# A change to a kernel

A Trainium2 kernel in raw Bass. Each change is traced through the code before it is run; then its result is given, and at the end why.

## The inputs

From the reference program:

~~~python
D_MODEL = 1024
BATCH = 1
SEQ = 256
DEPTH = 1
HEAD_DIM = 64
POOL_WIDTH = D_MODEL // 4
POOL_WINDOWS = (2, 4, 8, 16)
POOL_GROUPS = len(POOL_WINDOWS)
POOL_GROUP_DIM = POOL_WIDTH // POOL_GROUPS
ATTN_WIDTH = D_MODEL - POOL_WIDTH
ATTN_HEADS = ATTN_WIDTH // HEAD_DIM
DILATION_CFG = ((128, 1), (512, 4), (2048, 16))
N_DIL = len(DILATION_CFG)
HEADS_PER_DIL = ATTN_HEADS // N_DIL
ATTN_OUT_WIDTH = HEADS_PER_DIL * HEAD_DIM
IN_PROJ_WIDTH = POOL_WIDTH + 3 * ATTN_WIDTH
OUT_PROJ_WIDTH = POOL_WIDTH + ATTN_OUT_WIDTH
ROT_DIM = HEAD_DIM // 4
ROPE_THETA = 500000.0
D_FF = 11 * D_MODEL // 4
CONV_WIDTH = 3
BLOCK = 128
NORM_EPS = 1e-6
N_MOD = 6
DEPTH_2 = 2
ROPE_THETA_2 = 10000.0
Q_BLOCK = 128
A_HEADS = 8
A_HEAD_DIM = 64
IDX_HEADS = 8
IDX_DIM = 64
DSA_TOPK_MAX = 256
B_HEADS = 8
B_HEAD_DIM = 64
MOBA_BLOCK = 256
MOBA_TOPK = 3
MOBA_Q_CHUNK = 16
EVEN_IN_COLS = int(sum(EVEN_COLS))
EVEN_SPLITS = tuple(int(c) for c in np.cumsum(EVEN_COLS)[:-1])
C_HEADS = 16
def setup_inputs(seed=0):
    out = dict(first_inputs(seed))
    for name, value in second_inputs(seed + 1).items():
        if name != "x":
            out[name + "_2"] = value
    return out
def setup_inputs(seed=0):
    import zlib
    import numpy as np
    out = dict(_drawn_inputs(seed))
    spreads = {}
    factors = {'b_pool': 3.189,
     'conv_b': 4.742,
     'attn_norm_2': 3.709,
     'ffn_norm_2': 8.0,
     'final_norm_2': 2.838,
     'mla_q_norm_2': 8.0,
     'mla_kv_norm_2': 8.0,
     'peer_w_q_2': 3.669,
     'peer_sub_keys_2': 3.68,
     'peer_u_2': 4.106,
     'peer_v_2': 3.675}
    for name, (base, spread) in spreads.items():
        noise = np.random.default_rng([zlib.crc32(name.encode()), seed]).standard_normal(out[name].shape)
        drawn = base * np.exp(spread * noise) if base else spread * noise
        out[name] = __import__('jax').numpy.asarray(drawn.astype(out[name].dtype))
    for name, factor in factors.items():
        out[name] = (out[name] * factor).astype(out[name].dtype)
    return out
~~~

## The kernel

This version passes the check below. Parts that the changes do not touch are left out, as marked.

~~~python
import numpy as np
import concourse.bass as bass
from concourse import mybir
from contextlib import ExitStack
F32 = mybir.dt.float32
U32 = mybir.dt.uint32
I32 = mybir.dt.int32
ALU = mybir.AluOpType
ACT = mybir.ActivationFunctionType
AX = mybir.AxisListType
D = 1024
NEG = -1.0e30
# ... lines 13 to 15 left out
NG = 16
# ... lines 17 to 21 left out
PROJ = {
    "win": (D, [(512 * i, 512) for i in range(5)]),
    "hyi": (D, [(0, 512), (512, 128), (640, 512), (1152, 72), (1224, 512), (1736, 512), (2248, 512)]),
    "hyo": (D, [(0, 512), (512, 512)]),
    "mli": (D, [(0, 512), (512, 512), (1024, 32)]),
    "muq": (768, [(512 * i, 512) for i in range(3)]),
    "mkv": (256, [(512 * i, 512) for i in range(4)]),
    "mlo": (D, [(0, 512), (512, 512)]),
    "wq": (D, [(512 * i, 512) for i in range(4)]),
}
HELD = {("down", 0, 0): 0, ("down", 0, 4): 2, ("down", 0, 8): 6, ("down", 0, 12): 8, ("down", 0, 16): 10,
# ... lines 33 to 39 stand in the diff
    def put(*step):
        steps.append(step)
    def ada():
        for i in range(4, 12):
# ... lines 44 to 54 left out
            elif i in (5, 6):
                put("finish", i - 1)
            yield
    def projection(name, tiles):
        K, cols = PROJ[name[0]]
        for c in range(len(cols)):
            now = tiles[:1] if (name[0], c) == ("win", 4) else tiles
            for k0 in range(0, K // 128, 4):
                for t in now:
                    put("mm", name, tiles, c, k0, t)
                    yield 0.85 * min(4, K // 128 - k0)
            for t in now:
                put("evac", name, c, t)
    def attention(name, units, cost, beside={}):
        for u in range(units + 2):
            if u < units:
                put("score", name, u)
            for step in beside.get(u, ()):
                put(*step)
# ... lines 74 to 101 left out
    for t in range(2):
        next(win)
        put("wT", 1, t)
    put("angles")
    for n, _ in enumerate(win, 1):
        if n % 2 == 0 and n < 17:
            next(mods)
# ... lines 109 to 113 left out
    for n, _ in enumerate(attention(("a1",), 8, 1.0, beside)):
# ... lines 115 to 120 left out
    for step in (("out", 0), ("sq", "y0"), ("norm", "y0"), ("add", "y0"), ("out", 1), ("sq", "f0"), ("norm", "f0"),
                 ("sq", "y1"), ("mod", "f0"), ("norm", "y1"), ("add", "y1")):
# ... lines 123 to 148 left out
    later = down_later()
    for _ in range(14):
        next(later)
    def out_projection(name, t, l):
        for n, units in enumerate(projection(name, (t,)), 1):
# ... lines 154 to 156 left out
    def hybrid(t):
# ... lines 158 to 169 left out
        put("index", t)
# ... lines 171 to 198 left out
    def choose(t, l):
        def pick(g):
            for part, units in enumerate((3.0, 3.0, 2.5, 2.5, 2.5, 2.5, 0.5)):
                put("pick", t, l, g, part)
                yield units
        picking = iter(())
        for g in range(4):
            for k0 in (0, 4):
                put("mm", ("wq", t, l), (t,), g, k0, t)
                yield 3.4
                if (g, k0) == (0, 0):
                    put("sq", f"c{t}{l}")
                    put("xT", t, l, 1)
                    put("keys", t, l, 0)
                    yield 2.0
                for _, units in zip(range(4), picking):
                    yield units
            put("qturn", t, l, g)
            if g == 0:
                put("norm", f"c{t}{l}")
                for part in (1, 2, 3):
                    put("keys", t, l, part)
                yield 3.0
            picking = pick(g)
        if (t, l) == (0, 0):
            yield from picking
        else:
            left.append(picking)
# ... lines 227 to 244 stand in the diff
            steps.extend(experts[at[0]])
            at[0] += 1
    def together(until, total, *slow):
        first, spent = at[0], 0.0
        for gen in slow:
            for units in gen:
                spent += units or 1.0
                upto(min(until, first + int((until - first) * spent / total)))
        upto(until)
# ... lines 254 to 265 stand in the diff
    while ("pick", 0, 0, 0, 6) not in steps:
        next(c00)
    put("norm", "g1")
    put("add", "g1")
    together(16 + 32 * 7, PACE[0], c00, hybrid(1), choose(1, 0))
    together(16 + 32 * 8, 16.0, left.pop())
# ... lines 272 to 278 stand in the diff
    put("sq", "fin1")
    put("norm", "fin1")
    return steps
class Lane:
    def __init__(self, eng):
        self.e, self.met = eng, {}
    def wait_ge(self, sem, n):
        if self.met.get(id(sem), 0) < n:
            self.met[id(sem)] = n
            self.e.wait_ge(sem, n)
def program(nc, a, out):
    ctx = ExitStack()
    with ctx:
        def sb(name, cols, dt=F32):
            return ctx.enter_context(nc.sbuf_tensor(name, [128, cols], dt))
        def sem(name):
            return ctx.enter_context(nc.semaphore(name))
        PS = ctx.enter_context(nc.psum_tensor("PS", [128, 4096], F32))
        consts = sb("consts", C_END)
        xs = sb("xs", 2 * D)
        hs = sb("hs", 2 * D)
        hTs = sb("hTs", 8 * 256)
        gains = sb("gains", 3 * D)
# ... lines 302 to 304 left out
        gring = sb("gring", NG * D)
# ... lines 306 to 309 left out
        sel_g = sb("sel_g", 2 * 128)
        acts = sb("acts", 2 * 128)
        ipos = sb("ipos", 4, I32)
        full = [sem(f"full{i}") for i in range(NB)]
        emptied = [sem(f"emptied{i}") for i in range(NB)]
        w_landed = [sem(f"w_landed{i}") for i in range(NW + len(HELD))]
        late_down = sem("late_down")
        halves = sem("halves")
        row_landed = [sem(f"row_landed{i}") for i in range(NG)]
        l_first, l_brow, l_cols, l_x, l_gain0, l_bias1, l_gains, l_tabs, l_pool, l_gains2 = (
            sem(n) for n in ("l_first", "l_brow", "l_cols", "l_x", "l_gain0", "l_bias1", "l_gains", "l_tabs", "l_pool", "l_gains2"))
        stored = sem("stored")
        w_read = sem("w_read")
        vec, ada_read, ms_done, h_ready, x_ready, roped, top_ready, angle, gains_free, ones_ready = (
            sem(n) for n in ("vec", "ada_read", "ms_done", "h_ready", "x_ready", "roped", "top_ready", "angle",
                             "gains_free", "ones_ready"))
        gate_in, chosen, dotted, weighted, y_added, row_added = (
            sem(n) for n in ("gate_in", "chosen", "dotted", "weighted", "y_added", "row_added"))
        sq_done, rt_done, exp_done, silu_exp, sin_done, ffn_act, gate_exp, act_done, diag_ready = (
# ... lines 329 to 334 stand in the diff
        held = sem("held")
        ident = consts[:, C_ID:C_ID + 128]
        def mask(g, t):
            return consts[:, C_MASK + 256 * g + 128 * (1 - t):C_MASK + 256 * g + 256]
# ... lines 339 to 341 left out
        x = [xs[:, D * t:D * (t + 1)] for t in range(2)]
        h = [hs[:, D * t:D * (t + 1)] for t in range(2)]
        hT = hTs[:, :].rearrange("p (k s) -> p k s", k=8)
        late = [gains[:, D * i:D * (i + 1)] for i in range(3)]
# ... lines 346 to 349 left out
        hbank, vbank = PS[:, 1024:2048], PS[:, 2048:3072]
        ybank = [PS[:, 512 * i:512 * (i + 1)] for i in (6, 7)]
        slot = [wring[:, 2048 * i:2048 * (i + 1)].rearrange("p (k n) -> p k n", n=512) for i in range(NW)]
        slot += [gring[:, D * i:D * i + (1024 if key[2] == 20 else 2048)].rearrange("p (k n) -> p k n", n=512)
                 for key, i in HELD.items()]
        row = [gring[:, D * i:D * (i + 1)] for i in range(NG)]
        gain = late + [gring[:, 13 * D:14 * D]]
# ... lines 357 to 365 left out
        mod = gring[:, 0:6 * D]
        sh_m, sc_m, gt_m, sh_f, sc_f, gt_f = (mod[:, D * i:D * (i + 1)] for i in range(6))
        poolB = gring[:, 6 * D:8 * D].rearrange("p (s g t) -> p s g t", s=2, g=4)
        bp = gring[:, 8 * D:8 * D + 512]
        wp = gring[0:64, 8 * D + 512:8 * D + 768].rearrange("p (g c) -> p g c", g=4)
        accs = [gring[:, 12 * D + 512 * i:12 * D + 512 * i + 512] for i in range(2)]
# ... lines 372 to 390 left out
        kf = work[:, 4608:6144].rearrange("p (h w) -> p h w", w=96)
        mkT = keep[:, 0:4096].rearrange("p (b s) -> p b s", b=16)
        mv = keep[:, 4096:6144].rearrange("p (t c) -> p t c", t=2)
        mqT = hTs[0:96, :].rearrange("p (b s) -> p b s", b=16)
# ... lines 395 to 402 stand in the diff
        norm_n = {s[1]: n for s, n in counted(("xnorm", "norm")).items() if s[0] == "norm"}
        h_n = {s[1]: n for n, s in enumerate((s for s in steps if s[0] == "mod" or (
            s[0] == "norm" and (s[1][0] in "hcm" or s[1][:3] == "fin"))), 1)}
        x_n = {s[1]: n for s, n in counted(("add",)).items()}
# ... lines 407 to 414 stand in the diff
        first_sum, last_sum, last_add = set(), set(), {}
        for tile in ((0, 0), (0, 1), (1, 0), (1, 1)):
            sums = [key for key in sum_n if key[0:2] == tile]
            first_sum.add(sums[0])
# ... lines 419 to 424 stand in the diff
        for s in steps:
            if s[0] == "evac" and (s[1][0], s[2]) == ("win", 3) or s[0] == "mrope" or (
                    s[0] == "evac" and s[1][0] == "hyi" and s[2] < 6):
                roped_n[s] = len(roped_n) + 1
        loads = []
        for s in steps:
            if s[0] == "ada":
                loads.append((s, 1))
            elif s[0] == "mm" and s[5] == s[2][0]:
                loads.append((("mm", s[1], s[3], s[4]), 1))
            elif s[0] == "keys" and s[3] == 0:
                loads.append((s[0:3], 1))
            elif s[0] == "wout":
                loads += [(("wout", c, 0), 1) for c in range(2)]
            elif s[0] == "up" and (s[1], s[2]) != (0, 1):
                loads += [(("up", s[1], g), 2) for g in range(2)]
            elif s[0] == "down" and s[1] == 0 and s[3] % 4 == 0:
                loads.append((("down", s[2], s[3]), 1))
        w_at, w_before, tally = {}, {}, [0] * NW
        for n, key in enumerate(HELD):
            w_at[key] = (NW + n, 16)
        ringed = [load for load in loads if load[0] not in HELD]
        for n, (key, parts) in enumerate(ringed):
# ... lines 448 to 451 left out
        ada_n = {(i, g): 2 * n + g + 1 for n, i in enumerate(ADA) for g in range(2)}
        w_free = {s: (ada_read, ada_n[s[1:]]) for s, _ in loads if s[0] == "ada" and s[1] >= 4}
# ... lines 454 to 466 left out
        def unit(name, u):
            if name[0] == "a1":
                t, hh = u // 4, u % 4
                segs = []
                for g in range(3):
                    hd = 4 * g + hh
                    r = 64 * (hd % 2)
                    segs.append((qkT[r:r + 64, hd // 2, 128 * t:128 * t + 128], qkT[r:r + 64, 6 + hd // 2, :],
# ... lines 475 to 477 left out
            if name[0] == "ml":
                ob = work[:, 3072:4096]
                return t, [(mqT[:, u, :], mkT[0:96, u, :], lambda kt: mv[:, kt, 64 * u:64 * u + 64],
                            mask(3, t))], float(np.float32(96 ** -0.5)), ob[:, 64 * u:64 * u + 64]
# ... lines 482 to 502 left out
        def tensor_engine(eng):
# ... lines 504 to 517 left out
            def ready(key):
                b, n, _ = use[key]
# ... lines 520 to 536 left out
            def ada(i, g):
# ... lines 538 to 544 left out
                b, n_full, _ = use[("total", i)]
                s, landed = w_at[("ada", i, g)]
                pe.wait_ge(w_landed[s], landed)
# ... lines 548 to 551 left out
            def total(i):
                if i >= 4:
                    take(("total", i), "vec")
                b, _, _ = use[("total", i)]
# ... lines 556 to 596 left out
            def mm(name, tiles, c, k0, t):
# ... lines 598 to 605 left out
                b, n_full, _ = use[("mm", name, c, t)]
                ps = PS[:, 512 * b:512 * b + n]
                key = ("mm", name, c, k0)
                s, landed = w_at[key]
                pe.wait_ge(w_landed[s], landed)
# ... lines 611 to 644 left out
            def score(name, u):
                t, segs, _, _ = unit(name, u)
# ... lines 647 to 663 left out
            def value(name, u):
                t, segs, _, _ = unit(name, u)
# ... lines 666 to 684 left out
            def apart(key, lhs, kt, groups, banks):
                for t in range(2):
                    for c in groups:
                        b, ps = take((*key, t, c))
                        for k in range(kt):
                            load = ("wout", c, 0)
                            s, landed = w_at[load]
                            pe.wait_ge(w_landed[s], landed)
# ... lines 693 to 699 left out
            def down(t, c, k):
# ... lines 701 to 706 left out
                s, landed = w_at[load]
                pe.wait_ge(w_landed[s], landed)
                first, last = (0, 21) if t == 0 or c == 0 else (8, 7)
# ... lines 710 to 720 left out
            def up(ch, half):
                if half or ch == 0:
                    if half == 0 or ch:
                        take(("ug", ch), "vec")
                        take(("uv", ch), "vec")
                c0, n = ((0, 128) if half == 0 else (128, 128)) if ch == 0 else (0, 256)
                if ch == 0:
                    for _, i0 in h_groups(f"f{half}"):
                        ready(("hT", f"f{half}", i0))
                for key, off in ((("ug", ch), 0), (("uv", ch), 256)):
                    b, n_full, _ = use[key]
                    for j in range(2):
                        for k in range(8):
                            s, landed = w_at[("up", ch, k // 4)]
                            pe.wait_ge(w_landed[s], landed)
# ... lines 736 to 747 left out
            def index(t):
# ... lines 749 to 753 left out
                for g in range(8):
                    r = 64 * (g % 2)
                    b, ps = take(("index", t, g), "act")
# ... lines 757 to 770 left out
            def keys(t, l, part):
                s, landed = w_at[("keys", t, l)]
                pe.wait_ge(w_landed[s], landed)
# ... lines 774 to 778 left out
                if part == 3:
                    w_free[("keys", t, l)] = (full[b], use[("ky", t, l, 12)][1])
            def qturn(t, l, g):
# ... lines 782 to 785 left out
                b, ps = take(("pick", t, l, g), "vec")
                for j in range(4):
                    ins = pe.e.matmul(ps[:, 128 * j:128 * j + 128], cqT[:, 4 * g + j, :], kyT[:, 4 * g + j, :],
                                      start=True, stop=True)
                ins.then_inc(full[b], 1)
            def expert(l, t, hd, j):
# ... lines 792 to 808 stand in the diff
                    "qturn": qturn, "v": expert}
            for s in steps:
                if s[0] in does:
                    does[s[0]](*s[1:])
        def emptying(lane, me, copy):
            def arrived(key):
                b, n, _ = use[key]
# ... lines 816 to 820 left out
            def there(key):
                b, n, _ = use[key]
                lane.wait_ge(emptied[b], n)
            def turned(key, n, dst, before=None):
                for i0 in range(0, n, 4):
                    if use[(*key, i0)][2] == me:
                        if before:
                            before()
# ... lines 829 to 832 left out
            def hturn(name, *_):
# ... lines 834 to 864 left out
            def attturn(name, u):
                pt, back = unit_bufs(name, u)[2:]
                ptv = pt.rearrange("p (b q) -> p b q", q=128)
                def before():
                    if u >= back:
                        arrived(("value", name, u - back))
                turned(("pt", name, u), unit_blocks(name, u), lambda i0, n: ptv[:, i0:i0 + n, :], before)
# ... lines 872 to 905 left out
        def scalar_engine(eng):
# ... lines 907 to 910 left out
            def start():
                s = small[:, 448:480]
                there("c")
                ac.e.activation(s[:, 0:8], cT8, ACT.Exp, scale=-1.0).then_inc(silu_exp, 1)
# ... lines 915 to 921 left out
            def rows_ready(name):
# ... lines 923 to 926 left out
                elif name == "g0":
                    for c in range(2):
                        there(("dn", c))
                elif name == "g1":
                    ac.wait_ge(late_down, 1)
                elif name[:3] == "fin":
                    ac.wait_ge(y_added, y_n[(1, t)])
                elif name[0] == "f":
                    ac.wait_ge(x_ready, x_n[f"y{t}"])
                elif name[0] == "h":
                    ac.wait_ge(x_ready, x_n[f"g{t}"])
                elif name[0] == "c":
                    for c in range(2):
                        there(("mm", (("hyo", "mlo")[int(name[2])], t), c, t))
                elif name[2:]:
# ... lines 942 to 945 left out
            def norm(name):
                t, src, n, _, _, junk = norm_of(name)
                c = norm_small(name)
                rows_ready(name)
                if name == "g1":
                    ac.e.activation(h[1][:, 0:512], ybank[0], ACT.Square, accum_out=c[0])
                    ac.e.activation(h[1][:, 512:1024], ybank[1], ACT.Square, accum_out=c[1]).then_inc(sq_done, 1)
# ... lines 953 to 957 left out
                ac.e.activation(c[2], c[0], ACT.Sqrt, bias=eps, scale=1.0 / n).then_inc(rt_done, 1)
            def angles():
                for n, dst in enumerate((ss, cc), 1):
# ... lines 961 to 965 left out
            def score(name, u):
                t, segs, scale, _ = unit(name, u)
# ... lines 968 to 970 left out
                ac.e.activation(p, p, ACT.Exp, bias=s[:, 4:5], scale=scale, accum_out=s[:, 5:6]).then_inc(exp_done, 1)
# ... lines 972 to 975 left out
            def index(t):
                nk = 128 * (t + 1)
                for g in range(8):
                    q = work[:, 3584 + 256 * (g % 2):3584 + 256 * (g % 2) + nk]
                    ps = arrived(("index", t, g))
                    if g >= 2:
                        ac.wait_ge(index_read, 8 * t + g - 1)
                    freed(("index", t, g), ac.e.activation(q, ps[:, 0:nk], ACT.Relu))
            def keys(t, l, part):
# ... lines 985 to 987 left out
            def qturn(t, l, g):
# ... lines 989 to 992 left out
            def pick(t, l, g, part):
                if part == 5:
                    ga = sel_g[:, 128 * t + 32 * g:128 * t + 32 * g + 32]
                    ac.wait_ge(gate_in, chosen_n[(t, l, g)])
                    ac.wait_ge(h_ready, h_n[f"c{t}{l}"])
                    ac.e.activation(ga, ga, ACT.Exp, scale=root(t, l)).then_inc(gate_exp, 1)
            def gate(l, t, hd):
# ... lines 1000 to 1017 stand in the diff
                if j in mine:
# ... lines 1019 to 1025 stand in the diff
                if s[0] in own:
                    own[s[0]](*s[1:])
        index_read = sem("index_read")
        def vector_engine(eng):
# ... lines 1030 to 1077 left out
            def ada(i, g):
                ac = accs[i % 2]
                s, landed = w_at[("ada", i, g)]
                ve.wait_ge(w_landed[s], landed)
                if g == 0:
                    n = ADA.index(i)
# ... lines 1084 to 1086 left out
                mine = range(4) if i >= 4 else range(2)
                for k in mine:
# ... lines 1089 to 1093 left out
                    if k == mine[-1]:
# ... lines 1095 to 1125 left out
            def xnorm():
                c = norm_small("x")
                ve.wait_ge(sq_done, 2)
                e.tensor_scalar(c[1], c[0], 1.0 / D, EPS, ALU.mult, ALU.add).then_inc(ms_done, 1)
# ... lines 1130 to 1144 left out
            def norm(name):
                t, src, n, g, dst, _ = norm_of(name)
# ... lines 1147 to 1165 left out
            def add(name):
                t = int(name[1])
                gt = gt_m if name[0] == "y" else gt_f
                if name == "g1":
# ... lines 1170 to 1174 left out
                    e.tensor_tensor(x[1], x[1], h[1], ALU.add).then_inc(x_ready, 1)
# ... lines 1176 to 1178 left out
                e.tensor_tensor(x[t], x[t], y, ALU.add).then_inc(x_ready, 1)
# ... lines 1180 to 1217 left out
            def evac(name, c, t):
                key = ("mm", name, c, t)
                if name[0] == "win" and c == 3:
# ... lines 1221 to 1224 left out
                    last, total = rope(src, src, t, TR16, 24, work[:, o:o + 384], work[:, o + 512:o + 896])
# ... lines 1226 to 1232 left out
                elif name[0] == "hyi" and c < 6:
# ... lines 1234 to 1239 left out
                    last, total = rope(dst.rearrange("p (h w) -> p h w", w=64),
# ... lines 1241 to 1260 left out
                    ve.wait_ge(*freed(("py", t), e.tensor_tensor(cat[:, t, 0:256], ps[:, 0:256], bp[:, 0:256], ALU.add)))
                    done(e.tensor_tensor(cat[:, t, 0:256], cat[:, t, 0:256], bp[:, 256:512], ALU.mult))
            def score(name, u):
                t, segs, scale, _ = unit(name, u)
# ... lines 1265 to 1282 left out
                for g, (_, _, _, m) in enumerate(segs):
                    ps = arrived(("score", name, u, g))
                    last = freed(("score", name, u, g), e.tensor_tensor_reduce(
                        buf[:, nk * g:nk * g + nk], ps[:, 0:nk], m[:, 0:nk], 1.0, LOW, ALU.add, ALU.max, s[:, g:g + 1]))
                    ve.wait_ge(*last)
# ... lines 1288 to 1291 left out
                e.tensor_scalar(s[:, 4:5], top, -scale, None, ALU.mult).then_inc(top_ready, 1)
# ... lines 1293 to 1296 left out
            def value(name, u):
                t, _, _, dst = unit(name, u)
# ... lines 1299 to 1309 left out
            def up(ch, half):
# ... lines 1311 to 1314 left out
                for j in range(2):
                    jj = 2 * ch + j
                    acc = acc_[:, 256 * j:256 * j + 256]
                    gp = gate_ps[:, 256 * j:256 * j + 256]
                    ve.wait_ge(*done(e.tensor_scalar(acc, gp, cwT[:, 44 + jj:45 + jj], cwT[:, 66 + jj:67 + jj],
                                                     ALU.mult, ALU.add)))
                    ve.wait_ge(*done(e.scalar_tensor_tensor(acc[:, 1:256], gp[:, 0:255], cwT[:, 22 + jj:23 + jj],
# ... lines 1322 to 1330 left out
                freed(("uv", ch), e.tensor_tensor(gT[:, 2 * ch:2 * ch + 2, :],
                                                  acc_.rearrange("p (j s) -> p j s", j=2),
                                                  ps.rearrange("p (j s) -> p j s", j=2), ALU.mult))
# ... lines 1334 to 1339 left out
            def index(t):
# ... lines 1341 to 1353 left out
            def mrope_key(t):
# ... lines 1355 to 1357 left out
                last, total = rope(krt.unsqueeze(1), kr, t, TR32, 1, h[t][:, 0:32], h[t][:, 32:64])
# ... lines 1359 to 1361 left out
            def mrope(t):
# ... lines 1363 to 1367 left out
                last, total = rope(qv, qv, t, TR32, 16, h[t][:, 0:512], h[t][:, 512:1024])
# ... lines 1369 to 1376 left out
            def pick(t, l, g, part):
                b = use[("pick", t, l, g)][0]
# ... lines 1379 to 1388 left out
                ga = sel_g[:, 128 * t + 32 * g:128 * t + 32 * g + 32].rearrange("p (h k) -> p h k", h=2)
# ... lines 1390 to 1392 left out
                if part == 0:
                    arrived(("pick", t, l, g))
                    for i, s in zip(ks, sc):
                        done(e.max(tv[:, i, 0:8], s))
                    so_far()
                    for i, s in zip(ks, sc):
                        done(e.max_index(ti[:, i, 0:8], tv[:, i, 0:8], s))
                    for i, s in zip(ks[:3], sc):
                        done(e.match_replace(tmp[:, i % 4, :], tv[:, i, 0:8], s, LOW))
                    freed(("pick", t, l, g), e.match_replace(tmp[:, ks[3] % 4, :], tv[:, ks[3], 0:8], sc[3], LOW))
                elif part == 1:
                    so_far()
                    there(("pick", t, l, g))
# ... lines 1406 to 1410 left out
                elif part == 2:
# ... lines 1412 to 1423 left out
                elif part == 3:
# ... lines 1425 to 1432 left out
                elif part in (4, 5):
# ... lines 1434 to 1445 left out
                    ve.wait_ge(*done(e.tensor_tensor(eqh, eqh, tfh[:, :, s_, :].unsqueeze(2).to_broadcast([128, 2, 16, 16]),
                                                     ALU.mult)))
                    ve.wait_ge(*done(e.tensor_reduce(ee[:, 32 * s_:32 * s_ + 32], eq, AX.X, ALU.add)))
                else:
# ... lines 1450 to 1456 stand in the diff
                    ve.wait_ge(gate_exp, chosen_n[(t, l, g)])
                    ve.wait_ge(*done(e.tensor_reduce(s8[:, 0:2], ga, AX.X, ALU.add)))
                    ve.wait_ge(*done(e.reciprocal(s8[:, 2:4], s8[:, 0:2])))
                    e.tensor_tensor(ga, ga, s8[:, 2:4].unsqueeze(2).to_broadcast([128, 2, 16]), ALU.mult).then_inc(chosen, 1)
            def hold():
                ve.wait_ge(h_ready, h_n["c11"])
                for b in range(2, 6):
                    ve.wait_ge(emptied[b], max(n for bank, n, _ in use.values() if bank == b))
# ... lines 1465 to 1475 stand in the diff
                ve.wait_ge(act_done, round_n[(l, t, hd)])
                ve.wait_ge(chosen, chosen_n[(t, l, hd // 2)])
                e.tensor_tensor(acts[:, c0:c0 + 16], acts[:, c0:c0 + 16], sel_g[:, c0:c0 + 16],
# ... lines 1479 to 1493 stand in the diff
                    ve.wait_ge(row_added, adds[-1])
                    ve.wait_ge(summed, sums[-1])
                    for n in range(2):
                        xn = x[t][:, 512 * n:512 * n + 512]
                        ins = e.tensor_tensor(xn, ybank[n], xn, ALU.add)
                    ins.then_inc(y_added, 1)
            own = {"start": start, "ada": ada, "finish": finish, "widen": widen, "shift": shift, "xnorm": xnorm, "xscale": xscale, "norm": norm, "add": add,
                   "angles": angles, "score": score, "value": value, "fold": fold, "up": up, "gfold": gfold,
                   "index": index, "mrope": mrope, "hold": hold, "u": dot, "gate": gate, "v": expert, "pick": pick}
            first = {"mod": modulate, "turn": attturn, "lin": mrope_key}
            own.update({"columns": columns, "hTe": hturn_gain, "lin": linturn, "xT": xturn})
            after = {"evac": evac, "py": py}
            for s in steps:
                for part in (first, does, own, after):
                    if s[0] in part:
                        part[s[0]](*s[1:])
        def sync_engine(eng):
            sp = Lane(eng)
            def weights(key, parts):
                s, _ = w_at[key]
# ... lines 1514 to 1518 left out
            def group(landed, *pairs):
                for dst, src in pairs:
                    sp.e.dma_start(dst, src).then_inc(landed, 16)
# ... lines 1522 to 1543 left out
            def poolload():
                group(l_pool, (gring[:, 6 * D:8 * D], a["pool_band"]),
# ... lines 1546 to 1573 left out
            def keys(t, l, part):
                if part:
                    return
                s, _ = w_at[("keys", t, l)]
                sp.wait_ge(*w_free[w_before[("keys", t, l)]])
# ... lines 1579 to 1596 left out
            does = {"start": start, "ada": ada, "angles": angles, "poolload": poolload, "mm": mm, "wout": wout, "up": up,
                    "warm": warm, "down": down, "keys": keys, "norm": norm}
            for s in steps:
                if s[0] in does:
                    does[s[0]](*s[1:])
# ... lines 1602 to 1631 stand in the diff
        block.scalar(scalar_engine)
        block.gpsimd(gpsimd_engine)
        block.sync(sync_engine)
def shape_constants():
    c = np.zeros((128, C_END), np.float32)
    c[:, C_ID:C_ID + 128] = np.eye(128, dtype=np.float32)
    t = (128 * np.arange(2)[None, :, None] + np.arange(128)[:, None, None])
    s = np.arange(256)[None, None, :]
    d = t - s
    m = np.zeros((128, 4, 2, 256), np.float32)
    for g, ok in enumerate(((d >= 0) & (d <= 128), (d >= 0) & (d % 4 == 0), (d >= 0) & (d % 16 == 0), d >= 0)):
        m[:, g] = np.where(ok, 0.0, NEG)
    c[:, C_MASK:C_MASK + 1024] = m[:, :, 1].reshape(128, 1024)
    f8 = np.float32(500000.0) ** (-np.arange(0, 16, 2, dtype=np.float32) / np.float32(16))
    f32_ = np.float32(1) / (np.float32(10000.0) ** (np.arange(0, 64, 2, dtype=np.float32) / np.float32(64)))
    f16 = np.float32(1) / (np.float32(10000.0) ** (np.arange(0, 32, 2, dtype=np.float32) / np.float32(32)))
    c[:, C_FREQ:C_FREQ + 112] = np.concatenate([f8, f8, f32_, f32_, f16, f16])
    c[:, C_SGN:C_SGN + 112] = np.concatenate([v * np.ones(n) for n in (8, 32, 16) for v in (-1, 1)])
    c[:, C_IOTA:C_IOTA + 16] = np.arange(16)
    tt, sx = np.arange(256)[None, :], np.arange(256)[:, None]
    band = np.zeros((256, 4, 256), np.float32)
    for g, w in enumerate((2, 4, 8, 16)):
        inside = (sx <= tt) & (sx > tt - w)
        band[:, g] = inside / np.minimum(tt + 1, w) - (sx == tt)
    band = band.reshape(2, 128, 4, 256).transpose(1, 0, 2, 3).reshape(128, 2048)
    return {"consts": c, "pool_band": np.ascontiguousarray(band)}
_INS = ["x", "c", "positions", "w_ada", "b_ada", "g_pre_mix", "g_post_mix", "g_pre_ffn", "g_post_ffn", "w_in",
        "w_pool", "b_pool", "pool_scale", "w_out", "w_up", "conv_w", "conv_b", "w_down", "positions_2",
        "attn_norm_2", "ffn_norm_2", "final_norm_2", "hyb_w_in_2", "hyb_w_out_2", "mla_w_in_2", "mla_q_norm_2",
        "mla_kv_norm_2", "mla_w_uq_2", "mla_w_ukv_2", "mla_w_out_2", "peer_w_q_2", "peer_sub_keys_2", "peer_u_2",
        "peer_v_2"]
def kernel(**inputs):
    import concourse.bacc as _bacc
    from concourse import mybir as _mybir
    from concourse.bass_utils import run_bass_kernel_spmd as _run
# ... lines 1667 to 1672 stand in the diff
        v = np.ascontiguousarray(value)
        arrays[f"in_{name}_dram"] = v
        args[name] = nc.dram_tensor(f"in_{name}_dram", v.shape, _mybir.dt.from_np(v.dtype),
                                    kind="ExternalInput").ap()
    out = nc.dram_tensor("out_0_dram", (1, 256, 1024), _mybir.dt.float32, kind="ExternalOutput").ap()
# ... lines 1678 to 1680 left out
~~~

## The check

Each version is built for the chip and then run in the instruction-level simulator with its race detector on. The run must end, and the outputs must be finite and agree with the reference within bounds. A version can fail by a data race, a semaphore race, a deadlock, NaN or inf, wrong values, a read of memory that it has not written, or a refusal by the build. The simulator fills memory that was never written with NaN and refuses most reads of bytes that still belong to an earlier tile.

## Change 1, to the kernel above

~~~diff
--- before.py
+++ after.py
@@ -33,7 +33,12 @@
         ("down", 0, 20): 4, ("down", 1, 0): 12, ("down", 1, 4): 14}
 SPOTS = {0: (0, 512), 512: (1536, 64), 640: (512, 512), 1152: (1664, 64), 1224: (1024, 512), 1736: (1792, 512)}
 def by_vector(l, t, hd, j):
-    return j % 2 == 1 and (hd < 4 and not ((l, t) == (0, 0) and hd < 2) or (l, t) == (1, 1))
+    if paired(l, t):
+        return j % 2 == 1 and hd > 0
+    return j % 2 == 1 and hd < 4 and not ((l, t) == (0, 0) and hd < 2)
+def paired(l, t):
+    return (l, t) == (1, 1)
+LAG = 2
 ROUNDS = [(l, tile, hd) for l in range(2) for tile in range(2) for hd in range(8)]
 def order():
     steps = []
@@ -227,18 +232,28 @@
     left = []
     experts = []
     waiting = []
-    for now, past in zip(ROUNDS + [None], [None] + ROUNDS):
-        if now == (1, 1, 1):
-            waiting = waiting + [("hold",)]
+    single = [r for r in ROUNDS if not paired(*r[:2])]
+    pairs = [(*r, j) for r in ROUNDS if paired(*r[:2]) for j in range(16)]
+    for now, past in zip(single, [None] + single):
         for j in range(16):
-            if now:
-                experts.append(waiting + [("u", *now, j)])
+            experts.append(waiting + [("u", *now, j)])
+            waiting = []
+            if past:
+                experts.append([("v", *past, j)])
+        waiting = [("gate", *now)]
+    for n in range(len(pairs) + LAG):
+        if n < 8:
+            for j in (2 * n, 2 * n + 1):
+                experts.append(waiting + [("v", *single[-1], j)])
                 waiting = []
-            if past:
-                experts.append(waiting + [("v", *past, j)])
-                waiting = []
-        if now:
-            waiting = [("gate", *now)]
+        step = []
+        if n < len(pairs):
+            if pairs[n][2:] == (1, 0):
+                step.append(("hold",))
+            step.append(("u", *pairs[n]))
+        if n >= LAG:
+            step.append(("v", *pairs[n - LAG]))
+        experts.append(step)
     at = [0]
     def upto(n):
         while at[0] < min(n, len(experts)):
@@ -254,12 +269,9 @@
     hy = hybrid(0)
     for _ in hy:
         if steps[-1][0] in ("score", "turn", "value"):
-            next(later)
+            for _ in zip(range(2), later):
+                pass
     c00 = choose(0, 0)
-    while ("qturn", 0, 0, 0) not in steps:
-        next(c00)
-    for _ in later:
-        pass
     while ("pick", 0, 0, 0, 5) not in steps:
         next(c00)
     put("sq", "g1")
@@ -272,7 +284,7 @@
     together(16 + 32 * 15, PACE[1], mla(0), choose(0, 1))
     together(16 + 32 * 16, 16.0, left.pop())
     together(16 + 32 * 23, PACE[2], mla(1), choose(1, 1))
-    together(16 + 32 * 24, 16.0, left.pop())
+    together(16 + 32 * 23 + 24, 16.0, left.pop())
     put("sq", "fin0")
     put("norm", "fin0")
     upto(10 ** 6)
@@ -329,6 +341,8 @@
             sem(n) for n in ("sq_done", "rt_done", "exp_done", "silu_exp", "sin_done", "ffn_act", "gate_exp",
                              "act_done", "diag_ready"))
         summed = sem("summed")
+        pair_act = sem("pair_act")
+        pair_weighted = sem("pair_weighted")
         last_half = sem("last_half")
         wide_ready = sem("wide_ready")
         shifted = sem("shifted")
@@ -395,8 +409,7 @@
         kyT = work[:, 0:2048].rearrange("p (b n) -> p b n", b=16)
         cqT = work[:, 2048:4096].rearrange("p (b n) -> p b n", b=16)
         qc = work[:, 6656:7168]
-        utab = a["peer_u_2"].rearrange("l n d -> (l n) d")
-        vtab = a["peer_v_2"].rearrange("l n d -> (l n) d")
+        tables = {"u": a["peer_u_2"].rearrange("l n d -> (l n) d"), "v": a["peer_v_2"].rearrange("l n d -> (l n) d")}
         steps = order()
         def counted(kinds):
             return {s: n for n, s in enumerate((s for s in steps if s[0] in kinds), 1)}
@@ -407,8 +420,20 @@
         unit_n = {s[1:]: n for s, n in counted(("score",)).items()}
         chosen_n = {s[1:4]: n for s, n in counted(("pick",)).items() if s[4] == 6}
         chosen_n = {key: n // 7 for key, n in chosen_n.items()}
-        gather_n = {s: n - 1 for s, n in counted(("u", "v")).items()}
-        gathers = [s for s in steps if s[0] in "uv"]
+        place, behind, slot_users, landings, free = {}, {}, {}, [0] * NG, 0
+        for s in (s for s in steps if s[0] in "uv"):
+            if s[0] == "v" and paired(*s[1:3]):
+                continue
+            i, n = free % NG, 2 if paired(*s[1:3]) else 1
+            landings[i] += 16
+            behind[s] = [slot_users[m] for m in range(i, i + n) if m in slot_users]
+            for m in range(i, i + n):
+                slot_users[m] = s if n == 1 else ("v", *s[1:])
+            place[s] = (i, landings[i])
+            if n == 2:
+                place[("v", *s[1:])] = (i + 1, landings[i])
+            free += n
+        landed_in = {s: i - (s[0] == "v" and paired(*s[1:3])) for s, (i, _) in place.items()}
         dot_n = {s[1:]: n for s, n in counted(("u",)).items()}
         sum_n = {s[1:]: n for n, s in enumerate((s for s in steps if s[0] == "v" and not by_vector(*s[1:])), 1)}
         add_n = {s[1:]: n for n, s in enumerate((s for s in steps if s[0] == "v" and by_vector(*s[1:])), 1)}
@@ -419,6 +444,7 @@
             last_sum.add(sums[-1])
             last_add[tile] = ([sum_n[sums[-1]]], [n for key, n in add_n.items() if key[0:2] == tile])
         round_n = {r: n for n, r in enumerate(ROUNDS, 1)}
+        pair_n = {key: n for n, key in enumerate((key for key in dot_n if paired(*key[:2])), 1)}
         last_of = [("v", l, t, 7, 15) for l, t in ((0, 0), (0, 1), (1, 0), (1, 1))]
         y_n = {(s[1], s[2]): n for n, s in enumerate(last_of, 1)}
         roped_n = {}
@@ -792,17 +818,17 @@
                 if by_vector(l, t, hd, j):
                     return
                 n = sum_n[(l, t, hd, j)]
-                i = gather_n[("v", l, t, hd, j)]
+                i, landed = place[("v", l, t, hd, j)]
                 if (l, t, hd, j) in first_sum and y_n[(l, t)] > 1:
                     pe.wait_ge(y_added, y_n[(l, t)] - 1)
                 elif (l, t, hd, j) in first_sum:
                     pe.wait_ge(x_ready, x_n["g1"])
                 pe.wait_ge(diag_ready, n)
-                pe.wait_ge(row_landed[i % NG], 16 * (i // NG + 1))
+                pe.wait_ge(row_landed[landed_in[("v", l, t, hd, j)]], landed)
                 d = diags[:, 128 * (n % 4):128 * (n % 4) + 128]
                 first, last = (l, t, hd, j) in first_sum, (l, t, hd, j) in last_sum
-                pe.e.matmul(ybank[0], d, row[i % NG][:, 0:512], start=first, stop=last)
-                pe.e.matmul(ybank[1], d, row[i % NG][:, 512:1024], start=first, stop=last).then_inc(summed, 1)
+                pe.e.matmul(ybank[0], d, row[i][:, 0:512], start=first, stop=last)
+                pe.e.matmul(ybank[1], d, row[i][:, 512:1024], start=first, stop=last).then_inc(summed, 1)
             does = {"start": start, "columns": columns, "ada": ada, "total": total, "wT": wturn, "mod": hturn, "hT": hturn, "mm": mm, "pm": pm, "qk": qkturn, "py": py, "score": score,
                     "turn": attturn, "value": value, "cat": catturn, "wout": wout, "up": up, "down": down, "hqk": hqk,
                     "index": index, "obT": obT, "lin": linturn, "mqk": mqk, "xT": xturn, "keys": keys,
@@ -1000,18 +1026,36 @@
                 c0 = 128 * t + 16 * hd
                 ac.wait_ge(dotted, 16 * round_n[(l, t, hd)])
                 ac.e.activation(acts[:, c0:c0 + 16], acts[:, c0:c0 + 16], ACT.Gelu).then_inc(act_done, 1)
-                if (l, t, hd) == (1, 1, 7):
+            def pair_gate(l, t, hd, j):
+                if not paired(l, t):
+                    return
+                c = 128 * t + 16 * hd + j
+                n = pair_n[(l, t, hd, j)]
+                ac.wait_ge(dotted, dot_n[(l, t, hd, j)])
+                ac.e.activation(acts[:, c:c + 1], acts[:, c:c + 1], ACT.Gelu).then_inc(pair_act, 1)
+                ac.wait_ge(chosen, chosen_n[(t, l, hd // 2)])
+                ac.wait_ge(pair_act, n)
+                ac.e.activation(acts[:, c:c + 1], acts[:, c:c + 1], ACT.Copy,
+                                scale=sel_g[:, c:c + 1]).then_inc(pair_weighted, 1)
+                if (hd, j) == (7, 15):
                     ac.e.activation(small[:, 22:23], small[:, 20:21], ACT.Sqrt)
             def diagonal(l, t, hd, j):
                 c = 128 * t + 16 * hd + j
                 n = sum_n[(l, t, hd, j)]
                 d = diags[:, 128 * (n % 4):128 * (n % 4) + 128]
-                ac.wait_ge(weighted, round_n[(l, t, hd)])
+                if paired(l, t):
+                    ac.wait_ge(pair_weighted, pair_n[(l, t, hd, j)])
+                else:
+                    ac.wait_ge(weighted, round_n[(l, t, hd)])
                 if n > 4:
                     ac.wait_ge(summed, n - 4)
                 ac.e.activation(d, ident, ACT.Copy, scale=acts[:, c:c + 1]).then_inc(diag_ready, 1)
             def expert(l, t, hd, j):
                 mine = [i for i in range(16) if not by_vector(l, t, hd, i)]
+                if paired(l, t):
+                    if j in mine:
+                        diagonal(l, t, hd, j)
+                    return
                 if j == 0:
                     for i in mine[:2]:
                         diagonal(l, t, hd, i)
@@ -1019,7 +1063,7 @@
                     for i in mine[mine.index(j) + 2:mine.index(j) + 3]:
                         diagonal(l, t, hd, i)
             own = {"start": start, "xnorm": xnorm, "sq": norm, "angles": angles, "warm": warm, "score": score, "up": up,
-                   "index": index, "keys": keys, "qturn": qturn, "pick": pick, "gate": gate, "v": expert}
+                   "index": index, "keys": keys, "qturn": qturn, "pick": pick, "gate": gate, "u": pair_gate, "v": expert}
             for s in steps:
                 if s[0] in does:
                     does[s[0]](*s[1:])
@@ -1450,7 +1494,7 @@
                     so_far()
                     ve.wait_ge(*done(e.scalar_tensor_tensor(ef[:, 0:32], ee[:, 0:32], 128.0, ee[:, 32:64], ALU.mult,
                                                             ALU.add)))
-                    if l:
+                    if l and not paired(l, t):
                         ve.wait_ge(*done(e.tensor_scalar(ef[:, 0:32], ef[:, 0:32], float(16384 * l), None, ALU.add)))
                     ic = 128 * t + 32 * g
                     done(e.tensor_copy(sel_idx[:, ic:ic + 32], ef[:, 0:32]))
@@ -1465,11 +1509,11 @@
                 e.tensor_copy(hbank, h[1]).then_inc(held, 1)
                 ve.wait_ge(held, 1)
             def dot(l, t, hd, j):
-                i = gather_n[("u", l, t, hd, j)]
+                i, landed = place[("u", l, t, hd, j)]
                 c = 128 * t + 16 * hd + j
                 ve.wait_ge(h_ready, h_n[f"c{t}{l}"])
-                ve.wait_ge(row_landed[i % NG], 16 * (i // NG + 1))
-                e.tensor_tensor_reduce(row[i % NG], row[i % NG], hbank if (l, t) == (1, 1) and hd else h[t], 1.0, 0.0, ALU.mult, ALU.add,
+                ve.wait_ge(row_landed[i], landed)
+                e.tensor_tensor_reduce(row[i], row[i], hbank if (l, t) == (1, 1) and hd else h[t], 1.0, 0.0, ALU.mult, ALU.add,
                                        acts[:, c:c + 1]).then_inc(dotted, 1)
             def gate(l, t, hd):
                 c0 = 128 * t + 16 * hd
@@ -1479,15 +1523,18 @@
                                 ALU.mult).then_inc(weighted, 1)
             def expert(l, t, hd, j):
                 if by_vector(l, t, hd, j):
-                    n, i = add_n[(l, t, hd, j)], gather_n[("v", l, t, hd, j)]
+                    n, (i, landed) = add_n[(l, t, hd, j)], place[("v", l, t, hd, j)]
                     c = 128 * t + 16 * hd + j
-                    ve.wait_ge(weighted, round_n[(l, t, hd)])
-                    ve.wait_ge(row_landed[i % NG], 16 * (i // NG + 1))
+                    if paired(l, t):
+                        ve.wait_ge(pair_weighted, pair_n[(l, t, hd, j)])
+                    else:
+                        ve.wait_ge(weighted, round_n[(l, t, hd)])
+                    ve.wait_ge(row_landed[landed_in[("v", l, t, hd, j)]], landed)
                     if n > 1:
                         ve.wait_ge(row_added, n - 1)
                     in_x = (l, t) != (1, 1)
-                    e.scalar_tensor_tensor(x[t] if in_x or (hd, j) == (7, 15) else vbank, row[i % NG], acts[:, c:c + 1],
-                                           x[t] if in_x or (hd, j) == (0, 1) else vbank, ALU.mult,
+                    e.scalar_tensor_tensor(x[t] if in_x or (hd, j) == (7, 15) else vbank, row[i], acts[:, c:c + 1],
+                                           x[t] if in_x or (hd, j) == (1, 1) else vbank, ALU.mult,
                                            ALU.add).then_inc(row_added, 1)
                 if (hd, j) == (7, 15):
                     sums, adds = last_add[(l, t)]
@@ -1602,30 +1649,31 @@
             sp.wait_ge(stored, 48)
         def gpsimd_engine(eng):
             gp = Lane(eng)
-            def gather(kind, table, l, t, hd, j):
-                i = gather_n[(kind, l, t, hd, j)]
+            def gather(kind, l, t, hd, j):
+                both = paired(l, t)
+                if both and kind == "v":
+                    return
+                i, _ = place[(kind, l, t, hd, j)]
                 c = 128 * t + 16 * hd + j
-                if i >= NG:
-                    before = gathers[i - NG]
+                for before in behind[(kind, l, t, hd, j)]:
                     if before[0] == "u":
                         gp.wait_ge(dotted, dot_n[before[1:]])
                     elif by_vector(*before[1:]):
                         gp.wait_ge(row_added, add_n[before[1:]])
                     else:
                         gp.wait_ge(summed, sum_n[before[1:]])
-                else:
+                if not behind[(kind, l, t, hd, j)]:
                     gp.wait_ge(late_down, 1)
-                if i == 5:
-                    gp.wait_ge(x_ready, x_n["g1"])
+                    if i == 5:
+                        gp.wait_ge(x_ready, x_n["g1"])
                 gp.wait_ge(chosen, chosen_n[(t, l, hd // 2)])
-                gp.e.indirect_dma_start(out=row[i % NG], out_offset=None, in_=table,
+                rows, width = (a["last_uv"], 2 * D) if both else (tables[kind], D)
+                gp.e.indirect_dma_start(out=gring[:, D * i:D * i + width], out_offset=None, in_=rows,
                                         in_offset=bass.IndirectOffsetOnAxis(ap=sel_idx[:, c:c + 1], axis=0)
-                                        ).then_inc(row_landed[i % NG], 16)
+                                        ).then_inc(row_landed[i], 16)
             for s in steps:
-                if s[0] == "u":
-                    gather("u", utab, *s[1:])
-                elif s[0] == "v":
-                    gather("v", vtab, *s[1:])
+                if s[0] in "uv":
+                    gather(*s)
         block = ctx.enter_context(nc.Block())
         block.tensor(tensor_engine)
         block.vector(vector_engine)
@@ -1667,6 +1715,7 @@
     nc = _bacc.Bacc("TRN2", target_bir_lowering=False, num_devices=1, dynamic_dma_scratch_size=8192)
     arrays, args = {}, {}
     given = {n: inputs[n] for n in _INS if n[:9] != "positions"}
+    given["last_uv"] = np.concatenate([inputs["peer_u_2"][1], inputs["peer_v_2"][1]], -1)
     given["pos"] = np.concatenate([np.asarray(inputs[n]).reshape(2, 128).T for n in ("positions", "positions_2")], 1)
     given.update(shape_constants())
     for name, value in given.items():
~~~

### Trace

1. The diff, in order.
 - `by_vector`: tile (1,1) now takes odd j with hd > 0. `paired` and `LAG = 2` are new.
 - `order()`: 24 single rounds, then 128 pairs interleaved with the last single round's "v" steps. "hold" moves to pair (1,1,1,0).
 - `later` is drawn two at a time, and its explicit drain is removed. The last `together` limit becomes 16+32*23+24.
 - New semaphores: `pair_act`, `pair_weighted`.
 - `tables` replaces `utab` and `vtab`.
 - `place`, `behind`, `landings`, `landed_in` replace `gather_n`; `pair_n` is new.
 - PE `expert` uses `place`. ScalarE gets `pair_gate` under "u".
 - `pick` drops the 16384*l offset for (1,1).
 - DVE `dot` and `expert` use `place`; the vbank seed moves to (1,1).
 - GpSimd gathers 2*D columns from `last_uv` into two `gring` slots.
 - The host builds `last_uv`.

2. Expert list lengths. `single` is ROUNDS without (1,1): 24 rounds, the last being (1,0,7). The first round gives 16 entries and the next 23 give 32 each, so 16+32*23 = 752. Each n < 8 then gives two "v" entries and one step, so 24 more. The limit 776 therefore ends exactly at n = 7. Picks of group 3 for (1,1) are all placed before n = 8, and pairs 0..7 use hd 0, group 0, which is already picked. The limit agrees.

3. Slots. Do two-slot gathers ever start at slot 15? The single rounds before the interleave give u for 24 rounds (384) and v for 23 (368), so `free` = 752, and 752 % 16 = 0. At n = 0 the v steps take slots 0 and 1 and the pair takes 2 and 3; n = 1 takes 4,5 and 6,7; n = 3 ends at 15. From n = 8 every gather takes two slots. The start is always even, so `row[i]` and `row[i+1]` fit in `gring`.

4. Landing counts. A pair increments `row_landed[i]` by 16 once. `landed_in` of the pair's v is (i+1) - 1 = i, with the same count `landings[i]`. The single form keeps i. A later gather into these slots waits on `slot_users`, the pair's v. That v follows its dot through `dotted`, `pair_act` and `pair_weighted`, so the first half, which the dot overwrites in place, is also finished with.

5. Index and table. `last_uv` joins `peer_u_2[1]` and `peer_v_2[1]` on the last axis, giving rows of 2*D. The offset of 16384 is dropped only for (1,1), so the index addresses layer 1's rows directly. `last_uv` goes through the `given` loop like the other arrays, and `a["last_uv"]` names it. Closed.

6. `pair_gate`. Gelu waits for its own `dotted` count, and the Copy waits for `pair_act` n, so the same-engine read is covered. The scale reads `sel_g` after `chosen`. The diagonal or the vector add then waits for `pair_weighted`. Each column has its own count.

7. vbank. With hd > 0, the first vector add of (1,1) is (1,1,1,1), which reads x[1] and writes vbank. It is pair 17, so its v stands in step n = 19, after "hold" at n = 16. The last, (7,15), writes x[1]. The seed condition `(hd, j) == (1, 1)` matches.

8. The `later` generator. 14 items are drawn earlier, then up to two per matching step of `hybrid(0)`. `zip(range(2), later)` loses no item because `range` is asked first. Whether the steps suffice rests on left-out lines, so nothing is concluded here.

9. PE order at the interleave. Each step appends to one list, and PE walks `for s in steps` in that order. For n = 0: v(1,0,7,0), v(1,0,7,1), u of pair 0. For n = 1: v(1,0,7,2), v(1,0,7,3), u of pair 1. For n = 2: v(1,0,7,4), v(1,0,7,5), u of pair 2, and then `if n >= LAG: step.append(("v", *pairs[n - LAG]))` adds v(1,1,0,0). The remaining v(1,0,7,6) to v(1,0,7,15) come at n = 3 to 7. Does tile (1,1) start in `ybank` while tile (1,0) is unfinished?

10. PE `expert` for (1,1,0,0): `by_vector` is false because j is even and hd is 0, so it runs on PE. It is the first key of its tile in `sum_n`, hence in `first_sum`. `last_of` gives `y_n` 1, 2, 3, 4 for (0,0), (0,1), (1,0), (1,1). The line `pe.wait_ge(y_added, y_n[(l, t)] - 1)` therefore waits for `y_added` >= 3.

11. Who raises `y_added` to 3? DVE `expert`, at `(hd, j) == (7, 15)` of tile (1,0), by `ins.then_inc(y_added, 1)`. Before that it executes `ve.wait_ge(summed, sums[-1])`, where `sums[-1]` is the count of the tile's last PE sum. For (1,0), hd 7 is not below 4, so every j of the round is on PE and the last sum is v(1,0,7,15).

12. v(1,0,7,15) stands on PE at n = 7, behind v(1,1,0,0) at n = 2. PE stops at the wait for 3 before issuing v(1,0,7,6). `summed` never reaches the count that DVE needs, and `y_added` stays at 2. Could another increment arrive? The only printed one is that at (7,15), and the (1,1) one needs PE too. The cycle PE → `y_added` → DVE → `summed` → PE is closed. In the old order every v of (1,0,7) preceded every v of (1,1), so this wait had been satisfiable.

13. The other engines do not break it. GpSimd can run ahead only until a slot behind an unfinished v, and ScalarE's `diagonal` stalls on `summed` n-4. The wait itself stops the `start=True` matmul from clearing unfinished sums in banks 6 and 7; per the Trainium skill's page on PSUM, such a start would drop the first group's partial sum. Wrong sums are thus prevented, at the price of a hang.

14. Weighing. Slots, landing counts, gates and the seed are consistent, and the `later` count cannot be settled from the printed lines. The cycle of steps 9 to 12 depends on no timing and is met on every schedule. The forecast is that the run stops with PE and VectorE waiting on each other.

Verdict before the run: it deadlocks (chance of passing: 3 in 100).

### Result

The version deadlocked.

~~~text
DeadlockException: Deadlock detected!
simulate(): machine quiescent with 26 timeline(s) still parked — deadlock:
  core 0 I-10139: parked on SemWait { wait: SyncWait { sync_type: semaphore, id: 181, ant_name: Some("summed"), wait_mode: sem_ge_imm, wait_value: Some(295), wait_reg: None }, receive_overhead_ns: 8 }
  core 0 I-13948: parked on SemWait { wait: SyncWait { sync_type: semaphore, id: 181, ant_name: Some("summed"), wait_mode: sem_ge_imm, wait_value: Some(295), wait_reg: None }, receive_overhead_ns: 8 }
  core 0 I-14846: parked on SemWait { wait: SyncWait { sync_type: semaphore, id: 159, ant_name: Some("h_ready"), wait_mode: sem_ge_imm, wait_value: Some(15), wait_reg: None }, receive_overhead_ns: 0 }
[cut]
~~~

## Trying a fix

Steps 9 to 12 found it. `summed` 295 is the sum of v(1,1,0,0), on which the two printed waits park; it stands before v(1,0,7,6), number 296. The third wait, `h_ready` 15, is not traced, and the message is cut. All sixteen last single v steps must come first.

~~~diff
--- before.py
+++ after.py
@@ -243,6 +243,6 @@
         waiting = [("gate", *now)]
     for n in range(len(pairs) + LAG):
-        if n < 8:
-            for j in (2 * n, 2 * n + 1):
+        if n < LAG:
+            for j in range(8 * n, 8 * n + 8):
                 experts.append(waiting + [("v", *single[-1], j)])
                 waiting = []
~~~

Eight single v steps now stand at n = 0 and eight at n = 1, before v(1,1,0,0) at n = 2. Pairs 0 and 1 take slots 8, 9 and 2, 3; each slot's earlier user stands earlier in the list, so GpSimd should not block. The limit 776 still ends at n = 7. ScalarE's lookahead diagonals again follow `sum_n`. The remaining risk is a value or race fault in the unreached pairs, and the left-out lines. Chance of passing: 77 in 100.

The patched version passed the check.

The run confirms that the reordered list ends and passes the check; the patched version was not run on a chip. The patch cures the fault and keeps the pairs and `LAG = 2`. It gives up the spread of single v steps beside pairs 2 to 7. `range(8 * n, 8 * n + 8)` covers sixteen values of j only with `LAG` at 2. Delaying the v steps of the pairs alone would still block GpSimd on slots 2 and 3.

## Why change 1 failed

On the in-order PE, a tile's first sum may stand only after every PE step that its wait depends on. The rule comes from the code: `pe.wait_ge(y_added, y_n[(l, t)] - 1)` stands against VectorE's `ve.wait_ge(summed, sums[-1])`. The old loop protected it by issuing every v of round (1,0,7) before any of (1,1).

A second rule is broken in the same interleave: `diag_ready` is a bare count, so ScalarE must build the diagonals in the order of `sum_n`. Its lookahead of two builds the diagonals of v(1,0,7,6) and v(1,0,7,7), numbers 296 and 297, before that of v(1,1,0,0). The count can then reach 295 while diagonal 295 is missing. The patched order, with no v of a pair among the single ones, meets both rules. The code's semaphore cycle would hang a chip too, not run.

The trace in hindsight. The forecast of a deadlock was right. Steps 9 to 12 decided it. Step 14's "PE and VectorE waiting on each other" holds only by way of GpSimd, not through VectorE's own wait on `summed`: in the printed order VectorE parks earlier, at the dot of pair 4, because GpSimd waits for v(1,1,0,0) before it gathers that pair into slots 2 and 3. VectorE's wait at (7,15), for sum 309, is not reached.

The trace missed the second fault, the order of the diagonals. The hang hides it, and the patched version has them in sequence. Step 8's doubt rested on left-out lines; the pass suggests that `later` is drawn often enough.

To carry over. When steps of a new accumulation tile are interleaved with the last steps of the old one, check that every step of the in-order engine on which the release of the new tile's first sum depends stands before that sum, and that counting semaphores such as `diag_ready` are still raised in the order in which their counts are numbered.
